# A change to a kernel

A Trainium2 kernel in raw Bass for eight cores. Each change is traced through the code before it is run; then its result is given, and at the end why.

## The inputs

From the reference program:

~~~python
D_MODEL = 1024
BATCH = 8
SEQ = 2048
DEPTH = 1
DEC_BATCH = 128
DEC_SEQ = 8
PAST_LEN = 16384
MIX_WIDTH = D_MODEL
RET_WIDTH = MIX_WIDTH // 2
RET_HEADS = 4
RET_HD = RET_WIDTH // RET_HEADS
CONV_WIDTH = MIX_WIDTH - RET_WIDTH
CONV_K = 3
RET_CHUNK = 128
ROPE_BASE = 10000.0
D_FF = ((8 * D_MODEL + 3 * 256 - 1) // (3 * 256)) * 256
IN_COLS = 4 * RET_WIDTH + 3 * CONV_WIDTH
NORM_EPS = 1e-6
GN_EPS = 1e-5
def setup_inputs(seed: int = 0) -> dict:
    key = jax.random.key(seed)
    ks = jax.random.split(key, 16)
    f32 = jnp.float32
    nrm = lambda k, s, sc: jax.random.normal(k, s, f32) * sc
    return {
        "x_prompt": nrm(ks[0], (BATCH, SEQ, D_MODEL), 1.0),
        "x_sample": nrm(ks[1], (DEC_BATCH, DEC_SEQ, D_MODEL), 1.0),
        "state_conv": nrm(ks[2], (DEPTH, DEC_BATCH, CONV_K - 1, CONV_WIDTH), 1.0),
        "state_ret": nrm(ks[3], (DEPTH, DEC_BATCH, RET_HEADS, RET_HD, RET_HD), 0.5),
        "norm1_g": 1.0 + nrm(ks[4], (DEPTH, D_MODEL), 0.01),
        "w_in": nrm(ks[5], (DEPTH, D_MODEL, IN_COLS), D_MODEL ** -0.5),
        "conv_w": nrm(ks[6], (DEPTH, CONV_K, CONV_WIDTH), 0.5),
        "ret_gn_g": 1.0 + nrm(ks[7], (DEPTH, RET_WIDTH), 0.01),
        "w_out": nrm(ks[8], (DEPTH, MIX_WIDTH, D_MODEL), MIX_WIDTH ** -0.5),
        "norm2_g": 1.0 + nrm(ks[9], (DEPTH, D_MODEL), 0.01),
        "w_gate": nrm(ks[10], (DEPTH, D_MODEL, D_FF), D_MODEL ** -0.5),
        "w_up": nrm(ks[11], (DEPTH, D_MODEL, D_FF), D_MODEL ** -0.5),
        "w_down": nrm(ks[12], (DEPTH, D_FF, D_MODEL), D_FF ** -0.5),
        "norm_f_g": 1.0 + nrm(ks[13], (D_MODEL,), 0.01),
    }
~~~

## The kernel

This version passes the check below. Parts that the changes do not touch are left out, as marked.

~~~python
import numpy as np
from contextlib import ExitStack
import concourse.bass as bass
import concourse.mybir as mybir
from concourse.bass_utils import run_bass_kernel_spmd
F32 = mybir.dt.float32
BF16 = mybir.dt.bfloat16
AF = mybir.ActivationFunctionType
ALU = mybir.AluOpType
D = 1024
SEQ = 2048
NCORES = 8
DEC_PER = 16
DEC_SEQ = 8
PAST_LEN = 16384
H = 4
HD = 128
CW = 512
DFF = 2816
NFC = 22
INC = 3584
NT = 17
SMP = 16
EPS = 1e-6
GN_EPS = 1e-5
NGU = 11
HB = DEC_PER // 2
HALF_POS = SEQ // 2
SOON = 4
LATER = 10
GUQ = 704
MIX = [[0, 1, 2, 3], [4, 5, 6, 7], [8, 9, 10, 11], [12, 13, 14, 15], [SMP]]
FFN = [[0, 1, 2, 3], [4, 5, 6, 7], [8, 9, 10], [11, 12, 13], [14, 15, SMP]]
BQ, BK, BV, BG, BB, BC, BX = range(7)
CONV_BLK = (BC, BX, BB)
LOAD_ORDER = (BQ, BK, BV, BG, BC, BX, BB)
FIRST = ("K0 X0*2 Y0 K0 X0 P0 Y0 X0 K0 P0 Y0 X4 P0 Y0 K0*6 P0 Y4 Q0*3 P4 Q0 Q4 Q0*4 Q4 R0.00 Q0 X1 Q0 R0.01 Q0 Y1 Q0 R0.02 Q4 P1 "
         "G0 R0.10 G0 Z4 G0 X1 R0.03 G0 Y1 R0.11 G4 R0.04 P1 C0 R0.12 C0*2 X1 C0 R0.20 C4 Y1 R0.13 "
         "R0.21 C0*2 R0.22 P1 C0 R0.14 C0 R0.30 X1 C0*2 R0.31 R0.23 C0 Y1 C0 R0.32 C4 R0.24 C4 P1 R0.33 ")
MIDDLE = ("Qn Xm {0} Qn {1} Ym Qn {0} Gn Pm Gn Rn.00 Gn*2 Rn.01 J4 Qn Xm Qn Rn.02 Ym Qn S4 Bo W0 Bo Pm J4 Rn.03 Bo No Rn.10 Bo "
          "Rn.04 Mo Qn No Rn.11 Qn Mo Ho Qn Rn.12 Xm S4 Bo Ho W0 Bo Ym Bo Rn.13 Rn.20 No Bo J4 Pm Mo Qn Rn.14 No Qn Rn.21 Mo W0 "
          "Qn Ho Cn Rn.22 Xm Cn Ho S4 Cn Rn.30 Ym Cn Rn.23 Cn J4 Rn.31 Cn Rn.24 W0 Cn Rn.32 Cn Pm Cn Rn.33 Cn S4 Cn Rn.34 Cn ")
LAST = ("Q3*3 S4 G3*2 R3.00 G3 S4 G3 R3.01 Q3 S4 Q3 R3.02 Q3 B2 V4 B2 R3.03 B2 N2 R3.10 B2 R3.04 M2 Q3 N2 R3.11 Q3 M2 "
        "H2 Q3 R3.12 B2 L0 H2 B2*2 R3.13 R3.20 N2 B2 M2 Q3 R3.14 N2 Q3 R3.21 M2 Q3 H2 C3 R3.22 C3 L0*3 H2 C3 R3.30 B4*2 "
        "C3 R3.23 C3 R3.31 N4 C3 R3.24 C3 R3.32 M4 C3*2 R3.33 H4 C3*2 R3.34 C3 ")
DRAIN = ("F0*4 L0*5 B3*2 F0*2 V3 N3 B3*2 F0 M3 F0 N3 H3 B3*2 M3 F0*2 N3 H3 B3*2 L0*2 W0*2 M3 F0*2 H3 N3 F0*2 M3 F0*2 H3 "
# ... lines 47 to 60 left out
        name, _, times = word.partition("*")
# ... lines 62 to 64 left out
        for _ in range(int(times or 1)):
# ... lines 66 to 69 left out
WORK = _work()
def qstep(g, k):
    if g == 4:
        return k, 0
    return (k // 4, k % 4) if g == 0 else (k % 3, k // 3)
def cstep(g, k):
    if g == 4:
        return None, k
    if g == 0:
        return (k, 0) if k < 4 else ((k - 4) // 2, 1 + k % 2)
    return k // 3, k % 3
def dstep(b, k):
    return (k % 4, k // 4) if b == 0 else (k // 2, k % 2)
def _count():
    bank, tp, so, oo, xo, no, ro, eo = {}, {}, {}, {}, {}, {}, {}, {}
    def b(key):
        bank[key] = len(bank)
    for st, g, k in WORK:
        T = MIX[g] if st not in "FDEU" else FFN[g]
# ... lines 89 to 137 left out
            s, half = dstep(g, k)
            b(("d", T[s], half))
        elif st == "E":
            eo[T[k]] = len(eo)
    return bank, tp, so, oo, xo, no, ro, eo
BANK, TP, SO, OO, XO, NO, RO, EO = _count()
BY_ON = sorted(OO, key=OO.get)
BY_X = sorted(XO, key=XO.get)
BY_N = sorted(NO, key=NO.get)
BY_ROT = sorted(RO, key=RO.get)
def _const_tables():
    half = HD // 2
    inv = (np.float32(10000.0) ** (-(np.arange(half, dtype=np.float32)) / np.float32(half))).astype(np.float32)
    gam = 1.0 - 2.0 ** (-5.0 - np.arange(H, dtype=np.float64))
    tabs = np.zeros((NT, 2, 128, 512), np.float32)
    p = np.arange(128)
    for t in range(NT):
        if t != SMP:
            pos = (128 * t + p).astype(np.float32)
            power = 128.0 * t + p + 1.0 - HALF_POS
        else:
            pos = (PAST_LEN + (p % DEC_SEQ)).astype(np.float32)
            power = (p % DEC_SEQ) + 1.0 - DEC_SEQ
        ang = (pos[:, None] * inv[None, :]).astype(np.float32).astype(np.float64)
        for i, scale in enumerate((gam[None, :] ** power[:, None], gam[None, :] ** (-power[:, None]) * (HD ** -0.5))):
            tabs[t, i, :, 0:256] = (np.cos(ang)[:, None, :] * scale[:, :, None]).reshape(128, 256)
            tabs[t, i, :, 256:512] = (np.sin(ang)[:, None, :] * scale[:, :, None]).reshape(128, 256)
    j = p[:, None]
    i = p[None, :]
    mask_p = (j <= i).astype(np.float32)
    mask_s = ((j <= i) & (j // DEC_SEQ == i // DEC_SEQ)).astype(np.float32)
    m1 = (p[:, None] // DEC_SEQ == np.arange(DEC_PER)[None, :]).astype(np.float32)
    return tabs, mask_p, mask_s, m1, gam ** float(SEQ - HALF_POS), gam ** float(DEC_SEQ)
def build_program():
    _, _, _, _, g_end, g_smp = _const_tables()
    nc = bass.Bass("TRN2", target_bir_lowering=False)
    def din(name, shape, dt=F32):
        return nc.dram_tensor(name, list(shape), dt, kind="ExternalInput").ap()
    def dout(name, shape, dt=F32):
        return nc.dram_tensor(name, list(shape), dt, kind="ExternalOutput").ap()
    def dtmp(name, shape, dt):
        return nc.dram_tensor(name, list(shape), dt, kind="Internal").ap()
    x_d = din("x", [NT * 128, D])
    sc_d = din("sconv", [2 * DEC_PER, CW])
    sr_d = din("sret", [DEC_PER, H, HD, HD])
    w_in_d = din("w_in", [D, INC])
    w_out_d = din("w_out", [D, D])
    w_gate_d = din("w_gate", [D, DFF])
    w_up_d = din("w_up", [D, DFF])
    w_down_d = din("w_down", [DFF, D])
    g1b_d = din("g1b", [128, D])
    g2b_d = din("g2b", [128, D])
    gfb_d = din("gfb", [128, D])
    gngT_d = din("gngT", [128, 4])
    cwT_d = din("cwT", [128, 4, 3])
    tabs_d = din("tabs", [NT, 2, 128, 512])
    maskp_d = din("mask_p", [128, 128])
    masks_d = din("mask_s", [128, 128])
    m1_d = din("m1", [128, DEC_PER])
    ident_d = din("ident", [128, 128])
    y_d = dout("y", [NT * 128, D])
    convp_d = dout("convp", [2, CW])
    retp_d = dout("retp", [H, HD, HD])
    convs_d = dout("convs", [2 * DEC_PER, CW])
    rets_d = dout("rets", [DEC_PER, H, HD, HD])
    gate_s = dtmp("gate_s", [D, DFF], BF16)
    up_s = dtmp("up_s", [D, DFF], BF16)
    x2_s = dtmp("x2_s", [NT, 128, D], F32)
    h2_s = dtmp("h2_s", [NT, 128, D], BF16)
    with ExitStack() as st:
        def sb(stack, name, shape, dt=F32):
            return stack.enter_context(nc.sbuf_tensor(name, [128] + list(shape), dt))
        def sem(name):
            return st.enter_context(nc.semaphore(name))
# ... lines 212 to 222 left out
        bnag = sb(st, "bnag", [H, 2])
        gvar = sb(st, "gvar", [H])
# ... lines 225 to 229 left out
        with ExitStack() as mix:
# ... lines 231 to 237 left out
            Rf = [sb(mix, "Rf%d" % i, [HB, HD]) for i in range(2)]
            Vblk = sb(mix, "Vblk", [HB, HD], BF16)
            qf = sb(mix, "qf", [H, 128])
            xTs = sb(mix, "xTs", [H, 128])
            h1s = sb(mix, "h1s", [8, 128], BF16)
            oTs = sb(mix, "oTs", [8, 128], BF16)
            sgTs = sb(mix, "sgTs", [4, 128], BF16)
            Ccps = sb(mix, "Ccps", [4, 128])
            us = sb(mix, "us", [4 * DEC_PER, 2 + DEC_SEQ])
            STs = sb(mix, "STs", [H, 128], BF16)
            h1T.append(sb(mix, "h1T1", [8, 512], BF16))
            tab = [sb(mix, "tab%d" % i, [512]) for i in range(4)]
            ra = [sb(mix, "ra%d" % i, [512]) for i in range(2)]
            rm = [sb(mix, "rm%d" % i, [512]) for i in range(2)]
            Ccp = [sb(mix, "Ccp%d" % i, [512]) for i in range(4)]
            u = sb(mix, "u", [2 + 512])
            oT = sb(mix, "oT", [8, 512], BF16)
            qk_tok = sb(mix, "qk_tok", [5, 2, 512], BF16)
            v_tok = sb(mix, "v_tok", [5, 512], BF16)
            sgT = sb(mix, "sgT", [4, 512], BF16)
            qkT = sb(mix, "qkT", [8, 128], BF16)
            ST = sb(mix, "ST", [H, 128], BF16)
            on = sb(mix, "on", [512], BF16)
# ... lines 261 to 264 left out
            maskp = sb(mix, "maskp", [128])
# ... lines 266 to 280 left out
        banks = [st.enter_context(nc.psum_tensor("pb%d" % i, [128, 512], F32)) for i in range(4)]
        pS = st.enter_context(nc.psum_tensor("pS", [128, 4, 128], F32))
        pO = st.enter_context(nc.psum_tensor("pO", [128, 4, 128], F32))
        pI = st.enter_context(nc.psum_tensor("pI", [128, 4, 128], F32))
        pT = st.enter_context(nc.psum_tensor("pT", [128, 8, 128], BF16))
        id_in, g1_in, g2_in, gf_in, const_in = sem("id_in"), sem("g1_in"), sem("g2_in"), sem("gf_in"), sem("const_in")
        w_in_in = [sem("w_in_in%d" % i) for i in range(7)]
        w_out_in = sem("w_out_in")
        gate_cast = [sem("gate_cast%d" % i) for i in range(4)]
        up_cast = [sem("up_cast%d" % i) for i in range(4)]
        gu_in = [sem("gu_in%d" % j) for j in range(NGU)]
        wdn_in = [sem("wdn_in%d" % i) for i in range(2)]
        xin_in = [sem("xin_in%d" % i) for i in range(2)]
        x_first = [sem("x_first%d" % i) for i in range(3)]
        xr_in = [sem("xr_in%d" % i) for i in range(2)]
        xb_in = [sem("xb_in%d" % i) for i in range(4)]
        tab_in = [sem("tab_in%d" % i) for i in range(4)]
        rf_in = [sem("rf_in%d" % i) for i in range(2)]
        h2T_in, sc_in = sem("h2T_in"), sem("sc_in")
        x2_out = [sem("x2_out%d" % i) for i in range(2)]
        rf_out = [sem("rf_out%d" % i) for i in range(2)]
        y_out = [sem("y_out%d" % i) for i in range(4)]
        h2_out, cvp_out, cvs_out, rp_out = sem("h2_out"), sem("cvp_out"), sem("cvs_out"), sem("rp_out")
        bank_full = [sem("bank_full%d" % i) for i in range(4)]
        pt_full, s_full, o_full, i_full = sem("pt_full"), sem("s_full"), sem("o_full"), sem("i_full")
        bank_free = [sem("bank_free%d" % i) for i in range(4)]
        pt_free, s_free, o_free = sem("pt_free"), sem("s_free"), sem("o_free")
        sq_done = [sem("sqx_done"), sem("sqh_done"), sem("sqy_done")]
# ... lines 309 to 313 left out
        block = st.enter_context(nc.Block())
        def filled(e, key):
            n = BANK[key]
            e.wait_ge(bank_full[n % 4], n // 4 + 1)
            return banks[n % 4]
        def drained(e, key):
            n = BANK[key]
            e.wait_ge(bank_free[n % 4], n // 4 + 1)
        def free_sem(key):
            return bank_free[BANK[key] % 4]
        def turned(e, key):
            e.wait_ge(pt_full, TP[key] + 1)
        def turned_out(e, key):
            e.wait_ge(pt_free, TP[key] + 1)
        def h1(g):
            return h1s if g == 4 else h1T[g % 2]
        def slot(t):
            return 4 if t == SMP else t % 4
        def cols(t):
            return slice(0, 128) if t == SMP else slice(128 * (t % 4), 128 * (t % 4) + 128)
        def before(seq, t):
            i = seq.index(t)
            return seq[i - 1] if i else None
        def x_buf(i):
            if 2 <= i < 5:
                return (xr[0][:, :], xr[1][:, :], Rf[0][:, :, :].rearrange("p b v -> p (b v)"))[i - 2], x_first[i - 2], 16
            n = i if i < 2 else i - 3
            return xin[n % 2][:, :], xin_in[n % 2], 16 * (n // 2 + 1)
        def last_conv(g):
            return ("c", 4, None, 2) if g == 4 else ("c", g, 3, 2)
        def tensor_program(pe):
            def bank_for(key):
                n = BANK[key]
                if n >= 4:
                    pe.wait_ge(bank_free[n % 4], n // 4)
                return banks[n % 4], bank_full[n % 4]
            def dense(key, chunks, N):
                bk, done = bank_for(key)
                for i, (lhsT, rhs) in enumerate(chunks):
                    ins = pe.matmul(bk[:, 0:N], lhsT=lhsT, rhs=rhs, start=(i == 0), stop=(i == len(chunks) - 1))
                ins.then_inc(done, 1)
            def dense4(key, w):
                bk, done = bank_for(key)
                for c in range(4):
                    for kc in range(8):
                        ins = pe.matmul(bk[:, c * 128:(c + 1) * 128], lhsT=w[:, kc, c * 128:(c + 1) * 128],
                                        rhs=h1s[:, kc, :], start=(kc == 0), stop=(kc == 7))
                ins.then_inc(done, 1)
            def turn(key, count, src):
                n = TP[key]
                if n:
                    pe.wait_ge(pt_free, n)
                for a in range(count):
                    ins = pe.transpose(out=pT[:, a, :], in_=src(a), identity=identb[:, :])
                ins.then_inc(pt_full, 1)
            pe.wait_ge(identb_done, 1)
            for stage, g, k in WORK:
                T = MIX[g] if stage not in "FD" else FFN[g]
                N = 128 * len(T)
# ... lines 373 to 412 left out
                elif stage == "R":
                    s, r = divmod(k, 5)
                    t = T[s]
                    if r == 0:
                        pe.wait_ge(qk_done, max(RO[t, BQ], RO[t, BK]) + 1)
                        turn(("qk", t), 8, lambda a: qk_tok[:, slot(t), a // 4, (a % 4) * 128:(a % 4 + 1) * 128])
                    elif r == 1:
# ... lines 420 to 446 left out
                elif stage == "S":
                    if k == 0:
                        pe.wait_ge(qk_done, RO[SMP, BK] + 1)
                        turn(("qk", SMP), 8, lambda a: qk_tok[:, 4, a // 4, (a % 4) * 128:(a % 4 + 1) * 128])
                    elif k == 1:
# ... lines 452 to 512 left out
        def scalar_program(act):
            prior = []
            def square(kind, n, col, src):
                if prior:
                    act.wait_ge(*prior.pop())
                prior.append((sq_done[kind], n + 1))
                c = kind * NT + col
                act.activation(out=junk[:, :], in_=src, func=AF.Square, scale=1.0 / 32.0,
                               accum_out=ss[:, c:c + 1]).then_inc(sq_done[kind], 1)
            act.wait_ge(pool_own, 1)
            act.activation(out=junk[:, 0:4], in_=mhalf[:, :], func=AF.Silu).then_inc(warm, 1)
            prior.append((warm, 1))
            def normed(t):
                act.wait_ge(gn_done, OO[t] + 1)
                prior_tile = before(BY_ON, t)
                if prior_tile is not None:
                    turned(act, ("on", prior_tile))
                for h in range(4):
                    ins = act.activation(out=on[:, h * 128:(h + 1) * 128], in_=pO[:, h, :], func=AF.Identity,
                                         scale=grstd[:, h:h + 1], bias=gnmr[:, h:h + 1])
                ins.then_inc(o_free, 1)
            for stage, g, k in WORK:
                T = MIX[g] if stage not in "FDEU" else FFN[g]
                N = 128 * len(T)
# ... lines 537 to 541 left out
                elif stage == "P":
                    t = T[k]
                    turned(act, ("x", t))
                    act.activation(out=h1(g)[:, :, cols(t)], in_=pT[:, :, :], func=AF.Copy).then_inc(pt_free, 1)
                elif stage == "Q":
                    blk, s = qstep(g, k)
                    t = T[s]
                    if blk == BV:
                        bk = filled(act, ("q", t, BV))
                        if 4 <= t < SMP:
                            act.wait_ge(i_full, t - 3)
                        act.activation(out=v_tok[:, slot(t), :], in_=bk[:, :], func=AF.Copy).then_inc(free_sem(("q", t, BV)), 1)
                elif stage == "G":
                    bk = filled(act, ("g", g, k))
                    if g == 4:
                        act.activation(out=sgTs[:, :, :], in_=bk[:, :], func=AF.Silu).then_inc(free_sem(("g", 4, 0)), 1)
                    else:
                        if k == 0 and g:
                            turned_out(act, ("on", MIX[g - 1][-1]))
                        act.activation(out=sgT[:, k, :], in_=bk[:, :], func=AF.Silu).then_inc(free_sem(("g", g, k)), 1)
                elif stage == "C":
                    cc, i = cstep(g, k)
                    if i == 0:
# ... lines 565 to 567 left out
                        dst = Ccps[:, :, :] if g == 4 else Ccp[cc][:, :]
                        act.activation(out=dst, in_=bk[:, :], func=AF.Copy).then_inc(free_sem(("c", g, cc, 0)), 1)
                elif stage == "R":
                    s, r = divmod(k, 5)
                    t = T[s]
                    if r == 0:
                        turned(act, ("qk", t))
                        act.activation(out=qkT[:, :, :], in_=pT[:, :, :], func=AF.Copy).then_inc(pt_free, 1)
                    elif r == 2:
                        act.wait_ge(i_full, t + 1)
                        if t < 15:
                            act.activation(out=Rbf[:, :, :], in_=pI[:, :, :], func=AF.Copy).then_inc(rbf_done, 1)
                        else:
                            for h in range(4):
# ... lines 582 to 585 left out
                elif stage == "S":
                    if k == 0:
                        turned(act, ("qk", SMP))
                        act.activation(out=qkT[:, :, :], in_=pT[:, :, :], func=AF.Copy)
                        act.activation(out=qf[:, :, :], in_=pT[:, 0:4, :], func=AF.Copy).then_inc(pt_free, 1)
                    elif 2 <= k < 10:
                        it = k - 2
                        h, c0 = it // 2, (it % 2) * 64
                        bk = filled(act, ("xt", it))
                        act.activation(out=xTs[:, h, c0:c0 + 64], in_=bk[:, 0:64], func=AF.Copy,
                                       scale=float(g_smp[h])).then_inc(free_sem(("xt", it)), 1)
                    elif k == 11:
                        normed(SMP)
# ... lines 599 to 606 left out
                elif stage == "H":
                    t = T[k]
                    turned(act, ("h", t))
                    if NO[t]:
                        act.wait_ge(h2_out, 16 * NO[t])
                    act.activation(out=h2st[:, :, :], in_=pT[:, :, :], func=AF.Copy).then_inc(pt_free, 1)
                    turned_out(act, ("h", t))
                    act.dma_start(out=h2_s[t], in_=h2st[:, :, :].rearrange("p kc n -> p (kc n)")).then_inc(h2_out, 16)
                elif stage == "F" and k % 2 == 0:
# ... lines 616 to 619 left out
                    elif g:
                        drained(act, ("f", g - 1, NFC - 2 + fc, 1))
                    act.activation(out=sgg[fc % 2][:, 0:N], in_=bk[:, 0:N], func=AF.Silu).then_inc(free_sem(("f", g, fc, 0)), 1)
                elif stage == "E":
                    t = T[k]
# ... lines 625 to 627 left out
        def vector_program(dve):
            owned = [0]
            def mark(ins):
                owned[0] += 1
                ins.then_inc(own, 1)
            def settle():
                dve.wait_ge(own, owned[0])
            def spread(t):
# ... lines 636 to 647 left out
                dve.wait_ge(ag_done, n + 1)
            def gated(t, dst, gate):
                turned(dve, ("on", t))
                for h in range(4):
                    ins = dve.scalar_tensor_tensor(out=dst[:, h, cols(t)], in0=pT[:, h, :], scalar=gngT[:, h:h + 1],
                                                   in1=gate[:, h, cols(t)], op0=ALU.mult, op1=ALU.mult)
                ins.then_inc(pt_free, 1)
            def taps(out, src, cc, L):
                mark(dve.tensor_scalar(out=out, in0=src(2), scalar1=cwT[:, cc, 2:3], scalar2=None, op0=ALU.mult))
                for j in (1, 0):
                    settle()
                    mark(dve.scalar_tensor_tensor(out=out, in0=src(j), scalar=cwT[:, cc, j:j + 1], in1=out,
                                                  op0=ALU.mult, op1=ALU.add))
# ... lines 661 to 663 left out
            for stage, g, k in WORK:
                T = MIX[g] if stage not in "FDEU" else FFN[g]
                N = 128 * len(T)
# ... lines 667 to 674 left out
                elif stage == "Z":
                    bk = filled(dve, "z")
                    dve.wait_ge(const_in, 80)
                    dve.tensor_copy(out=us[:, :, 0:2], in_=bk[:, 0:128].rearrange("p (b j) -> p b j", j=2)
                                    ).then_inc(free_sem("z"), 1)
                    drained(dve, "z")
                elif stage == "Q":
                    blk, s = qstep(g, k)
                    t = T[s]
                    if blk != BV:
                        i = RO[t, blk]
                        bk = filled(dve, ("q", t, blk))
                        dve.wait_ge(tab_in[i % 4], 16 * (i // 4 + 1))
                        if i >= 2:
                            dve.wait_ge(qk_done, i - 1)
                        cos = tab[i % 4][:, 0:256].rearrange("p (h d) -> p h d", h=4).unsqueeze(2).to_broadcast([128, 4, 2, 64])
                        sin = tab[i % 4][:, 256:512].rearrange("p (h d) -> p h d", h=4).unsqueeze(2).to_broadcast([128, 4, 2, 64])
                        ps4 = bk[:, :].rearrange("p (h t d) -> p h t d", h=4, t=2)
                        dve.tensor_tensor(out=ra[i % 2][:, :].rearrange("p (h t d) -> p h t d", h=4, t=2), in0=ps4, in1=cos,
                                          op=ALU.mult)
                        dve.tensor_tensor(out=rm[i % 2][:, :].rearrange("p (h t d) -> p h t d", h=4, t=2),
                                          in0=ps4[:, :, ::-1, :], in1=sin, op=ALU.mult).then_inc(free_sem(("q", t, blk)), 1)
                elif stage == "C" and g == 4:
                    cc, i = cstep(g, k)
                    u3 = us[:, :, :].rearrange("p (c b) l -> p c b l", c=4)
                    if i == 1:
                        drained(dve, ("c", 4, None, 0))
                        bk = filled(dve, ("c", 4, None, 1))
                        dve.tensor_tensor(out=us[:, :, 2:10], in0=bk[:, :].rearrange("p (b l) -> p b l", l=DEC_SEQ),
                                          in1=Ccps[:, :, :].rearrange("p c (b l) -> p (c b) l", l=DEC_SEQ),
                                          op=ALU.mult).then_inc(free_sem(("c", 4, None, 1)), 1)
                        drained(dve, ("c", 4, None, 1))
                        for c in range(4):
                            taps(Ccps[:, c, :].rearrange("p (b l) -> p b l", l=DEC_SEQ),
                                 lambda j: u3[:, c, :, j:j + DEC_SEQ], c, DEC_SEQ)
                        dve.tensor_copy(out=convT[:, :, :].rearrange("p c (b j) -> p (c b) j", j=2),
                                        in_=us[:, :, DEC_SEQ:DEC_SEQ + 2]).then_inc(convT_done, 1)
                    elif i == 2:
                        bk = filled(dve, ("c", 4, None, 2))
                        settle()
                        dve.tensor_tensor(out=oTs[:, 4:8, :], in0=bk[:, :].rearrange("p (c n) -> p c n", c=4),
                                          in1=Ccps[:, :, :], op=ALU.mult).then_inc(free_sem(("c", 4, None, 2)), 1)
                elif stage == "C":
                    cc, i = cstep(g, k)
# ... lines 719 to 724 left out
                    elif i == 1:
# ... lines 726 to 730 left out
                        dve.tensor_tensor(out=u[:, 2:514], in0=bk[:, :], in1=Ccp[cc][:, :],
                                          op=ALU.mult).then_inc(free_sem(("c", g, cc, 1)), 1)
                        drained(dve, ("c", g, cc, 1))
                        settle()
# ... lines 735 to 745 left out
                    else:
                        bk = filled(dve, ("c", g, cc, 2))
                        settle()
                        dve.tensor_tensor(out=oT[:, 4 + cc, :], in0=bk[:, :], in1=Ccp[cc][:, :],
                                          op=ALU.mult).then_inc(free_sem(("c", g, cc, 2)), 1)
                elif stage == "V":
                    nr = 32 if g == 4 else 2
                    bk = filled(dve, ("v", g))
                    dst = convs_o if g == 4 else convp_o
                    dve.tensor_copy(out=dst[0:nr, :, :], in_=bk[0:nr, :].rearrange("p (c n) -> p c n", c=4)).then_inc(free_sem(("v", g)), 1)
                elif stage == "R":
                    s, r = divmod(k, 5)
                    t = T[s]
                    if r == 1:
                        dve.wait_ge(s_full, SO[t] + 1)
                        dve.tensor_tensor(out=ST[:, :, :], in0=pS[:, :, :],
                                          in1=maskp[:, :].unsqueeze(1).to_broadcast([128, 4, 128]),
                                          op=ALU.mult).then_inc(s_free, 1)
                    elif r == 2:
                        spread(t)
                    elif r == 4:
                        drained(dve, ("g", g, 3))
                        gated(t, oT, sgT)
                elif stage == "S":
# ... lines 770 to 774 left out
                    elif 2 <= k < 10:
                        it = k - 2
                        for q4 in range(2):
                            bk = filled(dve, ("st", it, q4))
                            part = Rf[it % 2][:, 4 * q4:4 * q4 + 4, :]
                            dve.scalar_tensor_tensor(out=part, in0=part, scalar=float(g_smp[it // 2]),
                                                     in1=bk[:, :].rearrange("p (b v) -> p b v", b=4),
                                                     op0=ALU.mult, op1=ALU.add).then_inc(free_sem(("st", it, q4)), 1)
                    elif k == 10:
                        spread(SMP)
# ... lines 785 to 787 left out
                elif stage == "B":
# ... lines 789 to 793 left out
                    part = xr[n % 2][:, half * 512:(half + 1) * 512]
                    dve.tensor_tensor(out=part, in0=bk[:, :], in1=part, op=ALU.add).then_inc(free_sem(("o", t, half)), 1)
                elif stage == "M":
                    t = T[k]
# ... lines 798 to 804 left out
                elif stage == "F" and k % 2:
# ... lines 806 to 808 left out
                    dve.tensor_tensor(out=aT[:, fc, 0:N], in0=bk[:, 0:N], in1=sgg[fc % 2][:, 0:N],
                                      op=ALU.mult).then_inc(free_sem(("f", g, fc, 1)), 1)
                elif stage == "D":
                    s, half = dstep(g, k)
                    bk = filled(dve, ("d", T[s], half))
                    dve.wait_ge(xb_in[s], 16 * sum(s < len(FFN[b]) for b in range(g + 1)))
                    part = xr[s][:, half * 512:(half + 1) * 512]
                    dve.tensor_tensor(out=part, in0=bk[:, :], in1=part, op=ALU.add).then_inc(free_sem(("d", T[s], half)), 1)
                elif stage == "U":
                    t = T[k]
# ... lines 819 to 823 left out
        def gpsimd_program(pool):
            owned = [0]
            def mark(ins):
                owned[0] += 1
                ins.then_inc(pool_own, 1)
            def settle():
                pool.wait_ge(pool_own, owned[0])
            def load_w_in(blk):
                pool.dma_start(out=w_in[blk][:, :, :], in_=w_in_d[:, blk * 512:(blk + 1) * 512].rearrange("(kc p) n -> p kc n", p=128)
                               ).then_inc(w_in_in[blk], 16)
            def power(kind, n, t):
                c = kind * NT + t
                pool.wait_ge(sq_done[kind], n + 1)
                mark(pool.tensor_scalar(out=ms[:, c:c + 1], in0=ss[:, c:c + 1], scalar1=EPS, scalar2=None, op0=ALU.add))
                settle()
                pool.tensor_tensor(out=rstd[:, c:c + 1], in0=ms[:, c:c + 1], in1=mhalf[:, 0:1],
                                   op=ALU.pow).then_inc(rs_done[kind], 1)
            def head_norm(t):
                n = OO[t]
                pool.wait_ge(ag_done, n + 1)
                if n:
                    pool.wait_ge(o_free, n)
                pool.tensor_scalar(out=gvar[:, :], in0=bnag[:, :, 1], scalar1=GN_EPS, scalar2=None, op0=ALU.add)
                mark(pool.tensor_scalar(out=gnmr[:, :], in0=bnag[:, :, 0], scalar1=-1.0, scalar2=None, op0=ALU.mult))
                settle()
                mark(pool.tensor_tensor(out=grstd[:, :], in0=gvar[:, :], in1=mhalf[:, :], op=ALU.pow))
                settle()
                pool.tensor_tensor(out=gnmr[:, :], in0=gnmr[:, :], in1=grstd[:, :], op=ALU.mult).then_inc(gn_done, 1)
            mark(pool.memset(mhalf[:, :], -0.5))
            settle()
            for stage, g, k in WORK:
                T = MIX[g] if stage not in "FDEU" else FFN[g]
# ... lines 856 to 864 left out
                elif stage == "Q":
                    blk, s = qstep(g, k)
                    t = T[s]
                    if blk != BV:
                        i = RO[t, blk]
                        drained(pool, ("q", t, blk))
                        if 4 <= t < SMP:
                            pool.wait_ge(i_full, t - 3)
                        dst = qk_tok[:, slot(t), int(blk == BK), :].rearrange("p (h t d) -> p h t d", h=4, t=2)
                        ra4 = ra[i % 2][:, :].rearrange("p (h t d) -> p h t d", h=4, t=2)
                        rm4 = rm[i % 2][:, :].rearrange("p (h t d) -> p h t d", h=4, t=2)
                        pool.tensor_tensor(out=dst[:, :, 0, :], in0=ra4[:, :, 0, :], in1=rm4[:, :, 0, :], op=ALU.subtract)
                        pool.tensor_tensor(out=dst[:, :, 1, :], in0=ra4[:, :, 1, :], in1=rm4[:, :, 1, :],
                                           op=ALU.add).then_inc(qk_done, 1)
                elif stage == "R" and k % 5 == 2:
                    head_norm(T[k // 5])
                elif stage == "J":
                    it = k
                    h, b0 = it // 2, (it % 2) * HB
                    if it == 0:
                        drained(pool, ("q", SMP, BV))
                        pool.wait_ge(const_in, 80)
                    else:
                        filled(pool, ("st", it - 1, 1))
# ... lines 889 to 898 left out
                elif stage == "W" and k < 8:
                    src, dst, cast = ((w_gate_d, gate_s, gate_cast), (w_up_d, up_s, up_cast))[k % 2]
                    part = slice(GUQ * (k // 2), GUQ * (k // 2) + GUQ)
                    pool.dma_start(out=dst[:, part], in_=src[:, part]).then_inc(cast[k // 2], 16)
                elif stage == "W":
                    half = k - 8
                    if half == 0:
                        filled(pool, ("o", 15, 1))
                        pool.wait_ge(rp_out, 16)
                    pool.dma_start(out=wdn[:, :, half * 512:(half + 1) * 512],
                                   in_=w_down_d[:, half * 512:(half + 1) * 512].rearrange("(fc p) n -> p fc n", p=128)
                                   ).then_inc(wdn_in[half], 16)
        def sync_program(sp):
            def load_gu(j):
                if j == 0:
                    filled(sp, ("g", 3, 3))
                elif j < 4:
                    filled(sp, ("q", 15, BV))
                elif j == 4:
                    filled(sp, last_conv(3))
                    drained(sp, last_conv(3))
                elif j == 8:
                    sp.wait_ge(qk_done, len(RO))
                elif j == 9:
                    filled(sp, ("o", 15, 1))
                for tt, (src, cast) in enumerate(((gate_s, gate_cast), (up_s, up_cast))):
                    for part in {j * 256 // GUQ, (j * 256 + 255) // GUQ}:
                        sp.wait_ge(cast[part], 16)
                    sp.dma_start(out=gu[j][:, :, tt, :], in_=src[:, j * 256:(j + 1) * 256].rearrange("(kc p) n -> p kc n", p=128)
                                 ).then_inc(gu_in[j], 16)
            def load_x(i):
                dst, arrived, _ = x_buf(i)
                t = BY_X[i]
                sp.dma_start(out=dst, in_=x_d[t * 128:(t + 1) * 128, :]).then_inc(arrived, 16)
            def load_xr(n):
                t = BY_N[n]
                sp.dma_start(out=xr[n % 2][:, :], in_=x_d[t * 128:(t + 1) * 128, :]).then_inc(xr_in[n % 2], 16)
            def load_tab(i):
                t, blk = BY_ROT[i]
                sp.dma_start(out=tab[i % 4][:, :], in_=tabs_d[t, int(blk == BK)]).then_inc(tab_in[i % 4], 16)
            def load_state(it):
                h, b0 = it // 2, (it % 2) * HB
                sp.dma_start(out=Rf[it % 2][:, :, :], in_=sr_d[b0:b0 + HB, h, :, :].rearrange("b d v -> d b v")
                             ).then_inc(rf_in[it % 2], 16)
            def at_once(stage, g, k):
                T = MIX[g] if stage not in "FDEU" else FFN[g]
                if stage == "Y":
                    i = XO[T[k]]
                    sp.wait_ge(hb0_done, i + 1)
                    if i < 2 or 5 <= i < NT - 2:
                        load_x(i + 5 if i < 2 else i + 2)
                    elif i < 4:
                        load_xr(i - 2)
                    elif i == 4:
                        sp.dma_start(out=g2b[:, :], in_=g2b_d).then_inc(g2_in, 16)
                        load_state(1)
                        load_state(0)
                elif stage == "Q":
                    blk, s = qstep(g, k)
                    if blk != BV and RO[T[s], blk] + 4 < len(RO):
                        drained(sp, ("q", T[s], blk))
                        load_tab(RO[T[s], blk] + 4)
                elif stage == "L":
                    load_gu(k)
                elif stage == "F" and g == 0 and k == 0:
                    filled(sp, ("o", SMP, 1))
                    for i in range(2):
                        sp.wait_ge(rf_out[i], 64)
                    sp.wait_ge(cvs_out, 16)
                    sp.wait_ge(h2_out, 16 * (NO[3] + 1))
                    sp.dma_start(out=h2T[:, :, :, :], in_=h2_s[0:4].rearrange("t p (kc n) -> p t kc n", kc=8)).then_inc(h2T_in, 16)
                    sp.dma_start(out=gfb[:, :], in_=gfb_d).then_inc(gf_in, 16)
                elif stage == "D" and k == 0 and g < 4:
                    filled(sp, ("f", g, NFC - 1, 1))
                    T = FFN[g + 1]
# ... lines 974 to 976 left out
                elif stage == "F" and k >= 28 and k % 4 == 0 and (k - 28) // 4 < len(T):
# ... lines 978 to 981 left out
                    else:
                        sp.wait_ge(hb3_done, NT)
                        for i in range(2):
                            sp.wait_ge(x2_out[i], 16 * ((NT + 1 - i) // 2))
                    sp.dma_start(out=xr[s][:, :], in_=x2_s[T[s]]).then_inc(xb_in[s], 16)
            def soon(stage, g, k):
                T = MIX[g] if stage not in "FDEU" else FFN[g]
# ... lines 989 to 1012 left out
                    sp.dma_start(out=y_d[t * 128:(t + 1) * 128, :], in_=xr[k][:, :]).then_inc(y_out[k], 16)
            def later(stage, g, k):
                if stage == "S" and 2 <= k < 8:
                    it = k - 2
                    sp.wait_ge(rf_out[it % 2], 16 * (it // 2 + 1))
                    load_state(it + 2)
            load_x(0)
            sp.dma_start(out=identf[:, :], in_=ident_d).then_inc(id_in, 16)
            sp.dma_start(out=g1b[:, :], in_=g1b_d).then_inc(g1_in, 16)
            for i in range(1, 5):
                load_x(i)
            for i in range(4):
                load_tab(i)
            sp.dma_start(out=sc_tok[0:32, :, :], in_=sc_d.rearrange("b (c n) -> b c n", c=4)).then_inc(sc_in, 16)
            for dst, src in ((maskp[:, :], maskp_d), (masks[:, :], masks_d), (gngT[:, :], gngT_d), (cwT[:, :, :], cwT_d),
                             (m1c[:, :], m1_d)):
                sp.dma_start(out=dst, in_=src).then_inc(const_in, 16)
            for n in range(len(WORK) + LATER):
                if n < len(WORK):
                    at_once(*WORK[n])
                if SOON <= n < len(WORK) + SOON:
                    soon(*WORK[n - SOON])
# ... lines 1035 to 1048 left out
_CACHE = {}
def kernel(x_prompt, x_sample, state_conv, state_ret, norm1_g, w_in, conv_w, ret_gn_g, w_out, norm2_g,
           w_gate, w_up, w_down, norm_f_g):
    f = lambda a: np.ascontiguousarray(np.asarray(a, dtype=np.float32))
    x_prompt, x_sample, state_conv, state_ret = f(x_prompt), f(x_sample), f(state_conv), f(state_ret)
    if "nc" not in _CACHE:
        _CACHE["nc"] = build_program()
        _CACHE["consts"] = _const_tables()
    nc = _CACHE["nc"]
    tabs, mask_p, mask_s, m1, _, _ = _CACHE["consts"]
    shared = {
        "w_in": f(w_in)[0], "w_out": f(w_out)[0], "w_gate": f(w_gate)[0], "w_up": f(w_up)[0],
        "w_down": f(w_down)[0],
        "g1b": np.ascontiguousarray(np.broadcast_to(f(norm1_g)[0][None, :], (128, D))),
        "g2b": np.ascontiguousarray(np.broadcast_to(f(norm2_g)[0][None, :], (128, D))),
        "gngT": np.ascontiguousarray(f(ret_gn_g)[0].reshape(4, 128).T),
        "cwT": np.ascontiguousarray(f(conv_w)[0].reshape(3, 4, 128).transpose(2, 1, 0)),
        "gfb": np.ascontiguousarray(np.broadcast_to(f(norm_f_g)[None, :], (128, D))),
        "tabs": tabs, "mask_p": mask_p, "mask_s": mask_s, "m1": m1,
        "ident": np.eye(128, dtype=np.float32),
    }
    in_maps = []
    for c in range(NCORES):
        xs = x_sample[c * DEC_PER:(c + 1) * DEC_PER].reshape(DEC_PER * DEC_SEQ, D)
        m = dict(shared)
        m["x"] = np.ascontiguousarray(np.concatenate([x_prompt[c], xs], 0))
        m["sconv"] = np.ascontiguousarray(state_conv[0, c * DEC_PER:(c + 1) * DEC_PER].reshape(2 * DEC_PER, CW))
        m["sret"] = np.ascontiguousarray(state_ret[0, c * DEC_PER:(c + 1) * DEC_PER])
        in_maps.append(m)
    res = run_bass_kernel_spmd(nc, in_maps, core_ids=list(range(NCORES)))
    R = res.results
# ... lines 1080 to 1088 left out
~~~

## The check

Each version is built for the chip and then run in the instruction-level simulator with its race detector on. The run must end, and the outputs must be finite and agree with the reference within bounds. A version can fail by a data race, a semaphore race, a deadlock, NaN or inf, wrong values, a read of memory that it has not written, or a refusal by the build. The simulator fills memory that was never written with NaN and refuses most reads of bytes that still belong to an earlier tile. The race detector takes semaphore waits and drains, with what follows from them, as order. Queue order serves between TensorE's matmuls and transposes, except in the row-tile case below; on another engine it does not order a compute instruction's write after an earlier compute instruction's read, whatever the distance. It also counts as data races, when nothing orders them, two engines on one PSUM bank and 32-partition quadrant, reads included; two matmuls from different row tiles of one tiling mode into one bank and quadrant; and two Pool instructions in which different Q7 cores both read or both write the same 16 partitions, the cores being counted from each operand's start partition. A wait on an engine's compute instruction covers its earlier compute instructions. Most reads of SBUF or PSUM bytes last written under another tensor's name are refused, padding included.

## Change 1, to the kernel above

~~~diff
--- before.py
+++ after.py
@@ -144,12 +144,13 @@
 BY_ON = sorted(OO, key=OO.get)
 BY_X = sorted(XO, key=XO.get)
 BY_N = sorted(NO, key=NO.get)
-BY_ROT = sorted(RO, key=RO.get)
 def _const_tables():
     half = HD // 2
     inv = (np.float32(10000.0) ** (-(np.arange(half, dtype=np.float32)) / np.float32(half))).astype(np.float32)
     gam = 1.0 - 2.0 ** (-5.0 - np.arange(H, dtype=np.float64))
-    tabs = np.zeros((NT, 2, 128, 512), np.float32)
+    cs = np.zeros((128, NT, 2, 64), np.float32)
+    sig = np.zeros((128, NT, H), np.float32)
+    geps = np.zeros((128, NT, H), np.float32)
     p = np.arange(128)
     for t in range(NT):
         if t != SMP:
@@ -159,17 +160,18 @@
             pos = (PAST_LEN + (p % DEC_SEQ)).astype(np.float32)
             power = (p % DEC_SEQ) + 1.0 - DEC_SEQ
         ang = (pos[:, None] * inv[None, :]).astype(np.float32).astype(np.float64)
-        for i, scale in enumerate((gam[None, :] ** power[:, None], gam[None, :] ** (-power[:, None]) * (HD ** -0.5))):
-            tabs[t, i, :, 0:256] = (np.cos(ang)[:, None, :] * scale[:, :, None]).reshape(128, 256)
-            tabs[t, i, :, 256:512] = (np.sin(ang)[:, None, :] * scale[:, :, None]).reshape(128, 256)
+        cs[:, t, 0, :] = np.cos(ang)
+        cs[:, t, 1, :] = np.sin(ang)
+        sig[:, t, :] = gam[None, :] ** (-power[:, None]) * (HD ** -0.5)
+        geps[:, t, :] = GN_EPS * gam[None, :] ** (-2.0 * power[:, None])
     j = p[:, None]
     i = p[None, :]
     mask_p = (j <= i).astype(np.float32)
     mask_s = ((j <= i) & (j // DEC_SEQ == i // DEC_SEQ)).astype(np.float32)
     m1 = (p[:, None] // DEC_SEQ == np.arange(DEC_PER)[None, :]).astype(np.float32)
-    return tabs, mask_p, mask_s, m1, gam ** float(SEQ - HALF_POS), gam ** float(DEC_SEQ)
+    return cs, sig, geps, mask_p, mask_s, m1, gam ** float(SEQ - HALF_POS), gam ** float(DEC_SEQ)
 def build_program():
-    _, _, _, _, g_end, g_smp = _const_tables()
+    _, _, _, _, _, _, g_end, g_smp = _const_tables()
     nc = bass.Bass("TRN2", target_bir_lowering=False)
     def din(name, shape, dt=F32):
         return nc.dram_tensor(name, list(shape), dt, kind="ExternalInput").ap()
@@ -190,7 +192,9 @@
     gfb_d = din("gfb", [128, D])
     gngT_d = din("gngT", [128, 4])
     cwT_d = din("cwT", [128, 4, 3])
-    tabs_d = din("tabs", [NT, 2, 128, 512])
+    cs_d = din("cs", [128, NT, 2, 64])
+    sig_d = din("sig", [128, NT, H])
+    geps_d = din("geps", [128, NT, H])
     maskp_d = din("mask_p", [128, 128])
     masks_d = din("mask_s", [128, 128])
     m1_d = din("m1", [128, DEC_PER])
@@ -246,7 +250,9 @@
             us = sb(mix, "us", [4 * DEC_PER, 2 + DEC_SEQ])
             STs = sb(mix, "STs", [H, 128], BF16)
             h1T.append(sb(mix, "h1T1", [8, 512], BF16))
-            tab = [sb(mix, "tab%d" % i, [512]) for i in range(4)]
+            cs = sb(mix, "cs_sb", [NT, 2, 64])
+            sig = sb(mix, "sig_sb", [NT, H])
+            geps = sb(mix, "geps_sb", [NT, H])
             ra = [sb(mix, "ra%d" % i, [512]) for i in range(2)]
             rm = [sb(mix, "rm%d" % i, [512]) for i in range(2)]
             Ccp = [sb(mix, "Ccp%d" % i, [512]) for i in range(4)]
@@ -294,7 +300,8 @@
         x_first = [sem("x_first%d" % i) for i in range(3)]
         xr_in = [sem("xr_in%d" % i) for i in range(2)]
         xb_in = [sem("xb_in%d" % i) for i in range(4)]
-        tab_in = [sem("tab_in%d" % i) for i in range(4)]
+        cs_in = [sem("cs_in%d" % i) for i in range(2)]
+        decay_in = sem("decay_in")
         rf_in = [sem("rf_in%d" % i) for i in range(2)]
         h2T_in, sc_in = sem("h2T_in"), sem("sc_in")
         x2_out = [sem("x2_out%d" % i) for i in range(2)]
@@ -550,7 +557,11 @@
                         bk = filled(act, ("q", t, BV))
                         if 4 <= t < SMP:
                             act.wait_ge(i_full, t - 3)
-                        act.activation(out=v_tok[:, slot(t), :], in_=bk[:, :], func=AF.Copy).then_inc(free_sem(("q", t, BV)), 1)
+                        act.wait_ge(decay_in, 32)
+                        for h in range(4):
+                            ins = act.activation(out=v_tok[:, slot(t), h * 128:(h + 1) * 128], in_=bk[:, h * 128:(h + 1) * 128],
+                                                 func=AF.Copy, scale=sig[:, t, h:h + 1])
+                        ins.then_inc(free_sem(("q", t, BV)), 1)
                 elif stage == "G":
                     bk = filled(act, ("g", g, k))
                     if g == 4:
@@ -684,11 +695,11 @@
                     if blk != BV:
                         i = RO[t, blk]
                         bk = filled(dve, ("q", t, blk))
-                        dve.wait_ge(tab_in[i % 4], 16 * (i // 4 + 1))
+                        dve.wait_ge(cs_in[int(t >= 4)], 16)
                         if i >= 2:
                             dve.wait_ge(qk_done, i - 1)
-                        cos = tab[i % 4][:, 0:256].rearrange("p (h d) -> p h d", h=4).unsqueeze(2).to_broadcast([128, 4, 2, 64])
-                        sin = tab[i % 4][:, 256:512].rearrange("p (h d) -> p h d", h=4).unsqueeze(2).to_broadcast([128, 4, 2, 64])
+                        cos = cs[:, t, 0, :].unsqueeze(1).unsqueeze(1).to_broadcast([128, 4, 2, 64])
+                        sin = cs[:, t, 1, :].unsqueeze(1).unsqueeze(1).to_broadcast([128, 4, 2, 64])
                         ps4 = bk[:, :].rearrange("p (h t d) -> p h t d", h=4, t=2)
                         dve.tensor_tensor(out=ra[i % 2][:, :].rearrange("p (h t d) -> p h t d", h=4, t=2), in0=ps4, in1=cos,
                                           op=ALU.mult)
@@ -757,6 +768,8 @@
                     s, r = divmod(k, 5)
                     t = T[s]
                     if r == 1:
+                        if t == 0:
+                            dve.wait_ge(const_in, 80)
                         dve.wait_ge(s_full, SO[t] + 1)
                         dve.tensor_tensor(out=ST[:, :, :], in0=pS[:, :, :],
                                           in1=maskp[:, :].unsqueeze(1).to_broadcast([128, 4, 128]),
@@ -843,7 +856,8 @@
                 pool.wait_ge(ag_done, n + 1)
                 if n:
                     pool.wait_ge(o_free, n)
-                pool.tensor_scalar(out=gvar[:, :], in0=bnag[:, :, 1], scalar1=GN_EPS, scalar2=None, op0=ALU.add)
+                pool.wait_ge(decay_in, 32)
+                pool.tensor_tensor(out=gvar[:, :], in0=bnag[:, :, 1], in1=geps[:, t, :], op=ALU.add)
                 mark(pool.tensor_scalar(out=gnmr[:, :], in0=bnag[:, :, 0], scalar1=-1.0, scalar2=None, op0=ALU.mult))
                 settle()
                 mark(pool.tensor_tensor(out=grstd[:, :], in0=gvar[:, :], in1=mhalf[:, :], op=ALU.pow))
@@ -933,9 +947,9 @@
             def load_xr(n):
                 t = BY_N[n]
                 sp.dma_start(out=xr[n % 2][:, :], in_=x_d[t * 128:(t + 1) * 128, :]).then_inc(xr_in[n % 2], 16)
-            def load_tab(i):
-                t, blk = BY_ROT[i]
-                sp.dma_start(out=tab[i % 4][:, :], in_=tabs_d[t, int(blk == BK)]).then_inc(tab_in[i % 4], 16)
+            def load_cs(i):
+                part = slice(0, 4) if i == 0 else slice(4, NT)
+                sp.dma_start(out=cs[:, part, :, :], in_=cs_d[:, part, :, :]).then_inc(cs_in[i], 16)
             def load_state(it):
                 h, b0 = it // 2, (it % 2) * HB
                 sp.dma_start(out=Rf[it % 2][:, :, :], in_=sr_d[b0:b0 + HB, h, :, :].rearrange("b d v -> d b v")
@@ -953,11 +967,6 @@
                         sp.dma_start(out=g2b[:, :], in_=g2b_d).then_inc(g2_in, 16)
                         load_state(1)
                         load_state(0)
-                elif stage == "Q":
-                    blk, s = qstep(g, k)
-                    if blk != BV and RO[T[s], blk] + 4 < len(RO):
-                        drained(sp, ("q", T[s], blk))
-                        load_tab(RO[T[s], blk] + 4)
                 elif stage == "L":
                     load_gu(k)
                 elif stage == "F" and g == 0 and k == 0:
@@ -1019,10 +1028,12 @@
             load_x(0)
             sp.dma_start(out=identf[:, :], in_=ident_d).then_inc(id_in, 16)
             sp.dma_start(out=g1b[:, :], in_=g1b_d).then_inc(g1_in, 16)
+            load_cs(0)
+            for dst, src in ((sig[:, :, :], sig_d), (geps[:, :, :], geps_d)):
+                sp.dma_start(out=dst, in_=src).then_inc(decay_in, 16)
             for i in range(1, 5):
                 load_x(i)
-            for i in range(4):
-                load_tab(i)
+            load_cs(1)
             sp.dma_start(out=sc_tok[0:32, :, :], in_=sc_d.rearrange("b (c n) -> b c n", c=4)).then_inc(sc_in, 16)
             for dst, src in ((maskp[:, :], maskp_d), (masks[:, :], masks_d), (gngT[:, :], gngT_d), (cwT[:, :, :], cwT_d),
                              (m1c[:, :], m1_d)):
@@ -1055,7 +1066,7 @@
         _CACHE["nc"] = build_program()
         _CACHE["consts"] = _const_tables()
     nc = _CACHE["nc"]
-    tabs, mask_p, mask_s, m1, _, _ = _CACHE["consts"]
+    cs, sig, geps, mask_p, mask_s, m1, _, _ = _CACHE["consts"]
     shared = {
         "w_in": f(w_in)[0], "w_out": f(w_out)[0], "w_gate": f(w_gate)[0], "w_up": f(w_up)[0],
         "w_down": f(w_down)[0],
@@ -1064,7 +1075,7 @@
         "gngT": np.ascontiguousarray(f(ret_gn_g)[0].reshape(4, 128).T),
         "cwT": np.ascontiguousarray(f(conv_w)[0].reshape(3, 4, 128).transpose(2, 1, 0)),
         "gfb": np.ascontiguousarray(np.broadcast_to(f(norm_f_g)[None, :], (128, D))),
-        "tabs": tabs, "mask_p": mask_p, "mask_s": mask_s, "m1": m1,
+        "cs": cs, "sig": sig, "geps": geps, "mask_p": mask_p, "mask_s": mask_s, "m1": m1,
         "ident": np.eye(128, dtype=np.float32),
     }
     in_maps = []
~~~

### Trace

**Step 1. Hunks in order.**
- `BY_ROT` goes. `_const_tables` returns `cs` [128,17,2,64], `sig` and `geps` [128,17,4] instead of `tabs`.
- `build_program` unpacks eight values, with `g_end, g_smp` still last.
- DRAM inputs `cs_d`, `sig_d`, `geps_d` replace `tabs_d`. SBUF `cs_sb`, `sig_sb`, `geps_sb` replace `tab0..3`.
- Semaphores `cs_in[0..1]` and `decay_in` replace `tab_in[0..3]`.
- ScalarE's `Q` for BV: one Copy becomes four, scaled by `sig[:, t, h:h+1]`.
- VectorE's `Q`: new wait, and `cos`/`sin` broadcast over heads. `R` r==1: a `const_in` wait when t is 0.
- Pool's `head_norm`: a `decay_in` wait; `gvar` is now `tensor_tensor` with `geps`.
- Sync: `load_cs` replaces `load_tab`; the `Q` branch of `at_once` goes; the preamble is reordered.
- Host: the new arrays enter `shared`.

Left-out lines include parts of `_count`, `_work`, `at_once`, `gpsimd_program`, `kernel`, `scalar_program`, `soon`, `spread`, `sync_program` and some allocations.

**Step 2. Is the algebra still right for the prompt?** Before, q carried gam^power and k carried gam^-power * HD^-0.5. Now both are plain rotations, and v carries `sig` = gam^-power * HD^-0.5. Token is the partition in both `qk_tok` and `v_tok`, so k^T v keeps the same product, and pI and the `g_end` factor stay valid. The output row loses gam^power per token and head. Variance is thus multiplied by gam^(-2 power), and `geps` is GN_EPS times exactly that. The normalised value comes out the same.

**Step 3. Is it right for the sample tile?** Power runs from -7 to 0. The old-state part is q R times `g_smp` (`scale=float(g_smp[h])`); it formerly carried gam^power through `qf`, and now loses it, as the intra-tile part does. The common factor is again gam^power, and `geps[:, 16, :]` matches. The new state is `g_smp` times Rf plus a product of k and a masked v. The lines that fill `Vblk` are left out, but Pool waits on `drained(pool, ("q", SMP, BV))` ahead of them, which fits reading `v_tok`.

**Step 4. Does the range overflow or underflow?** Worst head: gam = 0.96875, ln = -0.03175. At t=0, p=0, power = -1023, so `sig` is about 7e-15 × 0.088 = 7e-16. `geps` is 1e-5 × 6e-29 = 6e-34, above the smallest normal fp32, about 1.2e-38. So `grstd` is at most about 4e16. At t=15, p=127, power = 1024: `sig` is about 1e13, outputs about 1e15, squares 1e30, and a sum over 128 about 1e32, under 3e38. bf16 has fp32's exponent range, so `v_tok` and `Rbf` hold these values. No infinity follows.

**Step 5. ScalarE's four copies.** The trip for t=0 waits on the bank, then `decay_in` 32, then writes columns 0, 128, 256, 384. Only `ins`, the last, increments `bank_free`, and a wait on it covers the three before, so the bank is not reused early. The wait `i_full >= t-3` for t in 4..15 still precedes all four writes to slot t % 4; at t=4 it is 1, at t=15 it is 12. Slot 4 belongs to SMP alone. Is a pointer scale legal? The Trainium skill's ScalarE page gives scale as an immediate or a per-partition pointer, from SBUF, with PSUM inputs allowed. `sig[:, t, h:h+1]` is [128,1] fp32. Legal.

**Step 6. VectorE's rotation.** `cs[:, t, 0, :]` unsqueezed twice is [128,1,1,64], broadcast to [128,4,2,64] with zero steps; in0 has the same shape. One input is PSUM, the other SBUF, within the one-PSUM-input rule. t=0..3 wait `cs_in[0]`, whose DMA writes `slice(0, 4)`; t=4..15 and 16 wait `cs_in[1]`, which writes `slice(4, 17)`. Each semaphore has one increment of 16, so no other increment can meet it. `qk_done >= i-1` still guards `ra`/`rm` reuse.

**Step 7. `decay_in` and `const_in`.** Two DMAs of 16 share `decay_in`, and every wait asks for 32, the total; partial completion of both cannot give 32. `const_in` gets 5×16 = 80. All are issued by sync before its loop, with no wait ahead, so neither can block. The new wait at t=0 precedes the first `maskp` read.

**Step 8. Pool.** `bnag[:, :, 1]` (step 2) and `geps[:, t, :]` are [128,4] fp32 in SBUF, all starting at partition 0. The marked `gnmr` instruction comes after `gvar`, and `settle` covers both before the pow reads `gvar`. The previous pow was settled in the previous call, so the rewrite of `gvar` is ordered. `ag_done` still orders `bnag`.

**Step 9. Removed waits.** `tab_in` goes with its buffer. Sync loses `drained(sp, ("q", ...))`. Did later sync DMAs depend on it? `load_gu` 0..3 wait on ("g",3,3) or ("q",15,BV), later ones on `last_conv(3)`, `qk_done` at `len(RO)`, ("o",15,1). The x loads in the loop, the first two xr loads and the state loads have `hb0_done` or `rf_out`. Each printed load carries its own wait.

**Step 10. Size and shifted addresses.** tab was 4×2048 = 8192 B per partition. The new ones are 17×128×4 = 8704, plus 272 and 272: 9248 B. Growth is 1056 B; the total cannot be formed from the printed allocations. Everything after `tab` in the mix stack moves up. If gu tiles of 8×2×256×2 = 8192 B reuse this space, could a load overwrite live bytes?

**Step 11. Testing that.** `cs` is last read before the last `qk_done`; `sig` before v of tile 15 reaches TensorE; `geps` by `head_norm(15)`. In `LAST` R3.32 and R3.34 precede the final C3, and the transpose of `on` depends on `gn_done`; whether it sits before that final C3 on TensorE is in left-out lines. The wait at j=9, ("o",15,1), certainly follows it, since that matmul consumes `oT`. At j=8 the `qk_done` wait covers `cs`, and j=8 also follows j=4's `last_conv(3)` on the same queue. Under a plain ascending reuse gu8 would lie over `cs`, gu9 over the `cs` tail, `sig`, `geps` and most of `ra`/`rm`: all covered. In that layout moving upward puts `ra` and `rm` beneath the same or later-waiting loads. The FFN allocations are not printed, so no fault can be claimed.

**Step 12. Weighing.** Algebra, range, semaphores and operands close. The riskiest new access is the `geps` read late in the mix phase, in space the FFN reuses; `filled(sp, ("o", 15, 1))` closes it for the late loads. Residual doubt lies in total space and the unseen layout. The forecast is a pass.

Verdict before the run: it passes the check (chance of passing: 80 in 100).

### Result

The version passed the check. It also gave the right result on a Trainium2 chip.

## Why change 1 passed

A near version failed with a data race:

~~~text
RaceCondition: Single-core race (core 0)
READ(maskp) without proper synchronization with prior op WRITE(maskp) that updates const_in to 16, but this READ only waited on const_in >= 0. The prior op is SDMA packets on HWDGE queue of SP (qSPDynamicHW) engines 0,1,2,3,4,5,6,7,8,9,10,11,12,13,14,15 (#12 on engine 0).
Prior Instruction I-8853 :  SP DMACopy out=[dt.float32@maskp_set:[[128, 128], [1, 128]]] in=[dt.float32@mask_p_set:[[128, 128], [1, 128]]] queue=qSPDynamicHW mode=Copy oob_is_err=True cce_op=AluOpType.bypass single_packet=False ant_dge_precooked=True  update:S[const_in]+=16
[cut]
~~~

From that version to this one:

~~~diff
--- before.py
+++ after.py
@@ -769,4 +769,6 @@
                     t = T[s]
                     if r == 1:
+                        if t == 0:
+                            dve.wait_ge(const_in, 80)
                         dve.wait_ge(s_full, SO[t] + 1)
                         dve.tensor_tensor(out=ST[:, :, :], in0=pS[:, :, :],
~~~

The weak spot is the first `maskp` read. `FIRST` places `R0.01` ahead of `Z4`, whose `dve.wait_ge(const_in, 80)` is the next printed VectorE wait on that semaphore.

In the earlier kernel the likely protector was indirect. Before `R0.01` come eight non-BV `Q0` steps and two `Q4` steps, rotations 0 to 9. Rotations 4 to 9 waited on `tab_in` for loads that `at_once` issued on SP after the five constant DMAs. The DMA page says a completion increment lands only after every earlier write from that SDMA engine. The `maskp` DMA used engines 0 to 15 (message), and by that page's rule a 128-partition table also takes 16. So a full `tab_in` count implied that `maskp` had landed.

The change removes those loads and waits. Both `cs_in` DMAs are issued before the constants, so neither count covers them. `if t == 0: dve.wait_ge(const_in, 80)` restores the order: five increments of 16, all needed. Later tiles follow on the same engine.

The near version lacks only that wait. Its message reports WRITE(maskp) raising `const_in` to 16 and a read that waited on `const_in >= 0`. It does not print the reader; likely the `ST` product of `R0.01`.

The trace in hindsight. Step 7 decided it: the wait "precedes the first `maskp` read", and 5×16 = 80. It did not say why the wait had become necessary.

Step 9 is incomplete once and false once. "`tab_in` goes with its buffer" is true of the tables, but those waits likely also ordered `maskp`. "Each printed load carries its own wait" is false for the reused space: `load_gu` 5, 6, 7 and 10 take no branch and have only the cast waits, so for their destinations they rely on waits that SP made for earlier loads.

Steps 10 and 11 rested on unprinted FFN allocations and a guessed reuse layout; step 3 on the unseen `Vblk` lines. The passing check settles the space, layout and numerical doubts for this version, and the chip run agrees. The recounted figures (8192, 9248, 1056, 6e-34, 1e13) hold.

To carry over. When a change removes streamed DMA loads and their waits, list what else those waits ordered, such as constants issued earlier on the same SDMA engines, and find a direct wait before each first read of them.
